# A change to a kernel

A Trainium2 kernel in raw Bass. Each change is traced through the code before it is run; then its result is given, and at the end why.

## The inputs

From the reference program:

~~~python
D_MODEL = 1024
BATCH = 1
SEQ = 2048
DEPTH = 1
CHUNK = 64
EPS = 1e-6
NEG = -1e30
A_HEADS = 8
A_KV_HEADS = 2
A_HEAD_DIM = 64
A_WINDOW = 128
A_WIN_CHUNKS = A_WINDOW // CHUNK
B_HEADS = 8
B_HEAD_DIM = 64
B_KV_RANK = 128
IDX_HEADS = 8
IDX_DIM = 64
TOPK_MAX = 256
Q_BLOCK = 128
REL_BUCKETS = 32
REL_MAX_DIST = 128
N_BIAS_HEADS = A_HEADS + B_HEADS
D_FF = ((-(-8 * D_MODEL // 3)) + 255) // 256 * 256
A_Q_W = A_HEADS * A_HEAD_DIM
A_KV_W = A_KV_HEADS * A_HEAD_DIM
B_Q_W = B_HEADS * B_HEAD_DIM
IDX_Q_W = IDX_HEADS * IDX_DIM
SPLITS = [A_Q_W, A_KV_W, A_KV_W, B_Q_W, B_KV_RANK, IDX_Q_W, IDX_DIM, IDX_HEADS, D_MODEL, D_MODEL]
D_IN = sum(SPLITS)
kernel_name = "hybrid_swa_sink_dsa_gated_trunk"
_drawn_inputs = setup_inputs
def setup_inputs(seed: int = 0) -> dict:
    key = jax.random.key(seed)
    ks = jax.random.split(key, 20)
    f32 = jnp.float32
    def nrm(k, shape, scale):
        return jax.random.normal(k, shape, f32) * scale
    def gain(k, shape):
        return 1.0 + 0.02 * jax.random.normal(k, shape, f32)
    return {
        "x": jax.random.normal(ks[0], (BATCH, SEQ, D_MODEL), f32),
        "norm1_g": gain(ks[1], (DEPTH, D_MODEL)),
        "w_in": nrm(ks[2], (DEPTH, D_MODEL, D_IN), D_MODEL ** -0.5),
        "rel_bias": nrm(ks[3], (REL_BUCKETS, N_BIAS_HEADS), 0.5),
        "sinks": nrm(ks[4], (DEPTH, A_HEADS), 0.5),
        "kv_norm_g": gain(ks[5], (DEPTH, B_KV_RANK)),
        "w_uk": nrm(ks[6], (DEPTH, B_KV_RANK, B_HEAD_DIM), B_KV_RANK ** -0.5),
        "w_uv": nrm(ks[7], (DEPTH, B_KV_RANK, B_HEAD_DIM), B_KV_RANK ** -0.5),
        "w_branch_a": nrm(ks[8], (DEPTH, A_Q_W, D_MODEL), A_Q_W ** -0.5),
        "w_branch_b": nrm(ks[9], (DEPTH, B_Q_W, D_MODEL), B_Q_W ** -0.5),
        "w_out": nrm(ks[10], (DEPTH, D_MODEL, D_MODEL), D_MODEL ** -0.5),
        "norm2_g": gain(ks[11], (DEPTH, D_MODEL)),
        "w_ffn_gate": nrm(ks[12], (DEPTH, D_MODEL, D_FF), D_MODEL ** -0.5),
        "w_ffn_up": nrm(ks[13], (DEPTH, D_MODEL, D_FF), D_MODEL ** -0.5),
        "w_ffn_down": nrm(ks[14], (DEPTH, D_FF, D_MODEL), D_FF ** -0.5),
        "norm_f_g": gain(ks[15], (D_MODEL,)),
    }
def setup_inputs(seed=0):
    import zlib
    import numpy as np
    out = dict(_drawn_inputs(seed))
    spreads = {}
    factors = {'norm1_g': 5.125, 'sinks': 8.0, 'kv_norm_g': 8.0, 'norm2_g': 3.851, 'norm_f_g': 2.862}
    for name, (base, spread) in spreads.items():
        noise = np.random.default_rng([zlib.crc32(name.encode()), seed]).standard_normal(out[name].shape)
        drawn = base * np.exp(spread * noise) if base else spread * noise
        out[name] = __import__('jax').numpy.asarray(drawn.astype(out[name].dtype))
    for name, factor in factors.items():
        out[name] = (out[name] * factor).astype(out[name].dtype)
    return out
~~~

## The kernel

This version passes the check below. Parts that the changes do not touch are left out, as marked.

~~~python
import numpy as np
import concourse.bass as bass
from concourse import mybir
from contextlib import ExitStack
P = 128
ROWS = 512
JT = ROWS // P
HEADS, HD = 8, 64
KVH = 2
NEG = -1e30
EPS = 1e-6
LOWEST = -3e38
# ... lines 13 to 19 left out
        self.known, self.seen, self.now = known, {}, {}
    def made(self, sem, key, by=1):
        self.now[sem.name] = self.now.get(sem.name, 0) + by
        self.seen[(sem.name, key)] = self.now[sem.name]
        return by
    def n(self, sem, key):
        return self.known.get((sem.name, key), 1)
def trunk_program(nc, io, known):
# ... lines 28 to 40 left out
    n, made = C.n, C.made
    w_in = io["w_in"][0]
    COL = dict(aq=0, ak=512, av=640, bq=768, lat=1280, iq=1408, ikw=1920, gate=1992)
    with ExitStack() as ctx:
        top = (nc.sbuf_base + 63) // 64 * 64
        place = [top]
        def at(name, shape, dt, offset):
            return nc.alloc_sbuf_tensor_at(name, shape, dt, offset=offset)
# ... lines 49 to 83 left out
        RS, ES = new("RS", [P, JT, HEADS], f32), new("ES", [P, JT, HEADS], f32)
        place[0] += (split_at - place[0]) % 512
        rO, r1, rQ, rM, r3 = region(8192), region(32768), region(16384), region(16384), region(32768)
# ... lines 87 to 111 left out
        RELB = at("RELB", [BUCKETS, 2 * HEADS], f32, r1 + 3072)
        FT16 = at("FT16", [HEADS, 2, FTW], f32, r1 + 4096)
        WU = at("WU", [P, 2 * HD + HD], f32, r1 + 8192)
# ... lines 115 to 118 left out
        QH = dict(a=at("QA", [P, HEADS, ROWS], f32r, rX), b=at("QB", [P, HEADS, ROWS], f32r, rM))
        TABA, TABB = (at(s, [P, HEADS, BAND], f32, rT + 8192 * i) for i, s in enumerate(("TABA", "TABB")))
# ... lines 121 to 126 left out
        XV = [at(f"XV{i}", [P, 4, P], f32, r3 + 8192 + 2048 * i) for i in range(2)]
        PThi = [at(f"PThi{i}", [P, 4, P], f32r, r3 + 16384 + 4096 * i) for i in range(3)]
# ... lines 129 to 134 stand in the diff
        MASK = at("MASK", [P, JT, SEQ], bf16, rK)
        OThi = [at(f"OThi{i}", [P, ET, ROWS], f32r, (r1, rQ)[i]) for i in range(2)]
# ... lines 137 to 142 left out
        NLV = at("NLV", [P, 4, P], f32, r1 + 14336)
        NPhi = [at(f"NPhi{i}", [P, 4, P], f32r, rT + 8192 + 4096 * i) for i in range(2)]
        NPlo = [at(f"NPlo{i}", [P, 4, P], f32r, rT + 10240 + 4096 * i) for i in range(2)]
        GFB = at("GFB", [P, D], f32, r3 + 12288)
# ... lines 147 to 149 left out
        MGhi, MGlo = at("MGhi", [P, KT, ROWS], f32r, r3), at("MGlo", [P, KT, ROWS], f32r, r3 + 16384)
        FFhi, FFlo = at("FFhi", [P, SLOTS, ROWS], f32r, r3), at("FFlo", [P, SLOTS, ROWS], f32r, r3 + 16384)
        BANK = [ctx.enter_context(nc.psum_tensor(f"BANK{i}", [P, ROWS], f32)) for i in range(4)]
        LP = [ctx.enter_context(nc.psum_tensor(f"LP{i}", [P, LGW], f32)) for i in range(2)]
        def sem(name):
            return ctx.enter_context(nc.semaphore(name))
# ... lines 156 to 184 left out
        masked, negmax, probs, values_done = sem("masked"), sem("negmax"), sem("probs"), sem("values_done")
        x_copied, sink_ready, sums_whole = sem("x_copied"), sem("sink_ready"), sem("sums_whole")
# ... lines 187 to 192 stand in the diff
        rows_added, rows_squared = sem("rows_added"), sem("rows_squared")
        rows_normed = [sem(f"rows_normed{i}") for i in range(2)]
# ... lines 195 to 204 left out
        PLACES = BANK + LOW4
        def bank(key):
            return PLACES[C.known.get(("place", key), 0)]
        def in_tiles(t):
            return t[:, :].rearrange("p (e q) -> p e q", e=4)
# ... lines 210 to 219 left out
        def weights(w, rows, c0, width=P):
            return w[rows[0] * P:(rows[-1] + 1) * P, c0:c0 + width].rearrange("(k p) c -> p k c", p=P)
        def proj_jobs(b, kind, tiles, width=P):
# ... lines 223 to 246 left out
        JOBS = [job for b in range(NB) for job in projections(b)] + [job for b in range(NB) for job in output_jobs(b)]
# ... lines 248 to 265 left out
        PAIRS = JT * HEADS // 2
        def kinds(b):
            return ("a", "b") if b == 0 else ("b",)
        def quads(b):
            return [(kind, q) for kind in kinds(b) for q in range(PAIRS // 2)]
# ... lines 271 to 273 left out
        def groups(b, kind, p):
            tiles = key_tiles(b, kind, p // 4)[0]
            return [list(range(t, min(t + 2, tiles))) for t in range(0, tiles, 2)]
# ... lines 277 to 280 left out
        def first_at(b, kind, p):
            return all_groups(b).index((kind, p, 0))
        def end_at(b, kind, p):
            return all_groups(b).index(last_group(b, kind, p)[1:])
        def quad_end(b, kind, q):
            return end_at(b, kind, 2 * q + 1)
# ... lines 287 to 303 left out
        def score_times(b):
            times = [first_at(b, "a", p) - 9 for p in range(PAIRS)] if b == 0 else []
            masks, ring, k = mask_times(b)[len(times):], 2 if b else 4, 0
            for p in range(PAIRS):
                for _, u, _ in pair_heads(b, "b", p):
                    for c, w in chunks_of(u):
                        count = len(halves(c, w))
                        for a in range(count):
                            late, soon = masks[k] - (3 if p else 2) - (count - 1 - a), masks[k] - 1
# ... lines 313 to 315 left out
        def exp_times(b):
            times = [first_at(b, "a", p) - 4 for p in range(PAIRS)] if b == 0 else []
            for p in range(PAIRS):
                i, count = first_at(b, "b", p), len(groups(b, "b", p))
                times += [i - (4 if count > 3 else 3), i - 2]
                if len(chunks_of(pair_heads(b, "b", p)[0][1])) > 1:
                    times += [i, i + (2 if count > 6 else 1)]
# ... lines 323 to 328 stand in the diff
        NEAR_FIRST = (1, 7, 13, -1, 5, 11, -1, 5)
        def near_after(q):
# ... lines 331 to 335 left out
        def pair_place(b, key):
            if b + 1 == NB or key[0] not in ("fg", "fu"):
                return None, None
            k = [key[2] in part for part in PARTS].index(True)
# ... lines 340 to 393 left out
        def _(sp):
# ... lines 395 to 398 left out
            def load_constants():
# ... lines 400 to 403 left out
                for i, (dst, src) in enumerate(consts):
                    made(const_in, i, 16)
                    sp.dma_start(dst, src, allow_slow_non_contiguous=True).then_inc(const_in, 16)
# ... lines 407 to 419 left out
            def spill(key):
                kind, b, m = key
                rows = slice(b * ROWS, (b + 1) * ROWS)
# ... lines 423 to 427 left out
                if kind == "ak":
                    sp.wait_ge(k_ready, n(k_ready, (b, "ak", 2 * KVH - 1)))
                    for i, src in enumerate((AKShi, AKSlo)):
                        made(ak_out, (b, i), 16)
                        sp.dma_start(io["akd"][i, :, :, rows], src[:, :, :].bitcast(f32)).then_inc(ak_out, 16)
# ... lines 433 to 437 left out
                if kind == "bq" and m == 1:
                    sp.wait_ge(k_ready, n(k_ready, (b, "kb", 0)))
                    for i, src in enumerate((KBShi, KBSlo)):
                        made(kb_out, (b, i), 16)
                        sp.dma_start(io["kbd"][i, :, rows], src[:, :].bitcast(f32)).then_inc(kb_out, 16)
# ... lines 443 to 470 left out
            def load_queries(b, kind, i):
                s, q = a_in if kind == "a" else b_in, QH[kind][:, 4 * i:4 * i + 4, :].bitcast(f32)
                made(s, (b, 3 + i), 16)
                sp.dma_start(q.rearrange("p (m s) r -> p m (s r)", s=2),
                             io["qsp"]["ab".index(kind), b, 2 * i:2 * i + 2].rearrange("m p c -> p m c")).then_inc(s, 16)
# ... lines 476 to 483 left out
            def load_near(b, q):
# ... lines 485 to 490 left out
                keys = slice(b * ROWS + (j - 1) * P, b * ROWS + (j + 1) * P)
# ... lines 492 to 503 left out
            def load_tables():
                for r in range(2):
                    sp.wait_ge(q_out[r], n(q_out[r], QUERIES[-2 + r]))
                sp.wait_ge(ak_out, n(ak_out, (NB - 1, 1)))
# ... lines 508 to 513 stand in the diff
                if t == 23:
                    sp.wait_ge(mask_ready, n(mask_ready, (0, JT - 1)))
                    sp.wait_ge(bank_full, n(bank_full, ("iwt", NB - 1)))
# ... lines 517 to 540 left out
            for i, (key, src) in enumerate(JOBS):
                k, width = src.shape[1], src.shape[2]
# ... lines 543 to 553 left out
                sp.dma_start(raw, src).then_inc(w_in_sem[i % 2], 16)
                if i == 1:
                    load_constants()
# ... lines 557 to 568 stand in the diff
                        load_scores(b + 1, key[2] // 2)
                    q = near_load(b, key)
# ... lines 571 to 577 left out
                    if key == ("fu", b, FT - 1):
                        sp.wait_ge(near_valued, n(near_valued, (b + 1, PAIRS - 1)))
# ... lines 580 to 589 left out
                if key == ("fg", b, LAST + 2):
                    sp.wait_ge(bank_full, n(bank_full, rows_job(("fd", PARTS[-2][0]), b, 1, len(PARTS[-2]) // 2 - 1, JT - 1)))
                    made(gf_in, b, 16)
                    sp.dma_start(GFB[:, :], io["norm_f_g"].partition_broadcast(P)).then_inc(gf_in, 16)
# ... lines 594 to 601 left out
        def _(pool):
            def attend(b, first_job):
# ... lines 604 to 627 left out
                def lower_near(i):
                    u = units(b, "a")[i]
                    nc.gpsimd.tensor_scalar(NM[:, i % 4, :], MX[:, i % 4, :], -1.0, None, ALU.mult).then_inc(negmax, made(negmax, u))
                def lower(i):
# ... lines 632 to 634 left out
                    if key_tiles(b, "b", u[2])[0] > 2:
                        least = nc.gpsimd.tensor_scalar(NMB[:, slot, 0:1], MXB[:, slot, 0:1], MXB[:, slot, 1:2], -1.0, ALU.max, ALU.mult)
                    else:
                        least = nc.gpsimd.tensor_scalar(NMB[:, slot, 0:1], MXB[:, slot, 1:2], -1.0, None, ALU.mult)
                    least.then_inc(negmax, made(negmax, u))
                def split_low(e):
# ... lines 641 to 646 stand in the diff
                    steps = sum(len(chunks_of(v)) for v in units(b, "b")[:i + 1])
                    lower_times.append(mask_times(b)[(PAIRS if b == 0 else 0) + steps - 1])
# ... lines 649 to 651 left out
                for k, t in zip([p for p in range(PAIRS) for _ in range(2 * len(chunks_of(pair_heads(b, "b", p)[0][1])))],
                                mask_times(b)[-sum(2 * len(chunks_of(pair_heads(b, "b", p)[0][1])) for p in range(PAIRS)):]):
                    if k == len(combine_times):
                        combine_times.append(t - 2)
                if b == 0:
                    pool.wait_ge(taba_ready, HEADS)
                else:
                    pool.wait_ge(near_scored, n(near_scored, (b, PAIRS // 2 - 1)))
                pool.wait_ge(tabb_in, n(tabb_in, b))
                pool.wait_ge(mask_ready, n(mask_ready, (b, JT - 1)))
                if b == 0:
                    pool.wait_ge(ident_in, 16)
# ... lines 664 to 670 stand in the diff
                            add_sink(u)
                            lower_near(u)
                    while combined[0] < PAIRS and combine_times[combined[0]] <= i:
# ... lines 674 to 676 left out
                    while lowered[0] < len(lower_times) and lower_times[lowered[0]] <= i:
                        lower(lowered[0])
                        lowered[0] += 1
# ... lines 680 to 685 stand in the diff
                src = JOBS[i][1]
                k, width = (src.shape[1], src.shape[2]) if src.shape[2] <= P else (SLOTS, P)
# ... lines 688 to 692 left out
                nc.gpsimd.tensor_scalar(hi, raw, 1.0, 1.0, ALU.mult, ALU.mult).then_inc(w_hi, 1)
                pool.wait_ge(w_hi, i + 1)
                nc.gpsimd.tensor_tensor(lo, raw, hi.bitcast(f32), ALU.subtract).then_inc(w_split, 1)
            def near_norm(b, q):
                j, hs = q // 2, slice(4 * (q % 2), 4 * (q % 2) + 4)
                pool.wait_ge(near_inverted, n(near_inverted, (b, q)))
                nc.gpsimd.tensor_tensor(NLG[q % 2][:, :, :], NLG[q % 2][:, :, :], RS[:, j, hs].unsqueeze(2).to_broadcast([P, 4, BAND]),
                                        ALU.mult).then_inc(near_normed, made(near_normed, (b, q)))
# ... lines 701 to 717 left out
        def _(pe):
            rings = dict(bank=[(0,), (1,), (2,), (3,)], pair=[(0,), (1,), (2,)], values=[(0,)], trans=[(1,), (2,), (3,)],
                         low=[(4,), (5,), (6,), (7,)], logits=[(4, 5), (6, 7)], near_scores=[(4, 5)], near_turn=[(6,)],
# ... lines 721 to 723 left out
            def take(kind, sem_, key, use):
                places = rings[kind][taken[kind] % len(rings[kind])]
                taken[kind] += 1
                for done, what in [owner[i] for i in places[0:1] + tuple(i for i in places[1:] if owner.get(i) != owner.get(places[0]))
                                   if i in owner]:
                    pe.wait_ge(done, n(done, what))
                for i in places:
                    owner[i] = (sem_, key)
                C.seen[("place", use)] = places[0]
                return PLACES[places[0]] if len(places) == 1 else LP[places[0] // 2 % 2]
# ... lines 734 to 737 left out
            def job(mhi, mlo, release, ready=None, todo=None, owed=0, beside=None, ring="bank"):
                i = job_no[0]
                key, src = JOBS[i]
# ... lines 741 to 754 left out
            def branch(b, m, s, beside=None):
                i = job_no[0]
                job_no[0] += 1
                hi, lo = (w[i % 2][:, :, :].rearrange("p (k s) c -> p k (s c)", k=ET) for w in (WHI, WLO))
                for c in range(2):
                    dst = take("bank" if m or s else "low", *((m_split, (b, m + c)) if s else (gated, (b, m + c, s))),
                               ("br", b, m + c, s))
                    if c == 0:
                        pe.wait_ge(w_split, i + 1)
                    for e in range(ET):
                        if m + c == 0:
                            pe.wait_ge(os_ready[s], n(os_ready[s], (b, e)))
                        if beside is not None:
                            beside(c * ET + e)
                        last = three(dst[:, :], hi[:, e, c * P:(c + 1) * P], lo[:, e, c * P:(c + 1) * P], OThi[s][:, e, :],
                                     OTlo[s][:, e, :], e == 0, e == ET - 1)
                    last.then_inc(bank_full, made(bank_full, ("br", b, m + c, s)))
            def rows(stage, b, shi, slo, part, ready, beside=iter(()), between=None):
                for half in range(D // ROWS):
                    dst = [take("bank" if half else "low", rows_added, (b, stage, half, j), (*stage, b, half, j)) for j in range(JT)]
                    count = len(part) // 2 - (2 if half and between else 0)
# ... lines 776 to 792 left out
                    if count < len(part) // 2:
                        i = job_no[0]
                        job_no[0] += 2
                        for q, j in [(count, 0), (count, 1), (count + 1, 0), (count + 1, 1),
                                     (count, 2), (count, 3), (count + 1, 2), (count + 1, 3)]:
                            if j == 0:
                                pe.wait_ge(w_split, i + 1 + q - count)
# ... lines 800 to 897 left out
            def attend(b):
# ... lines 899 to 928 left out
                def transposes(kind, p, g):
                    grp = groups(b, kind, p)[g]
                    dst = in_tiles(take("trans", pt_ready, (b, kind, p, g), (b, kind, p, g)))
# ... lines 932 to 939 left out
                    last.then_inc(trans_full, made(trans_full, (b, kind, p, g)))
                def values(kind, p, g):
# ... lines 942 to 948 stand in the diff
                    r = (n(pt_hi, key) - 1) % 3
                    pe.wait_ge(pt_ready, n(pt_ready, key))
                    for e, t in enumerate(groups(b, kind, p)[g]):
# ... lines 952 to 957 left out
                def turn_back(kind, q):
                    dst = take("trans", o_ready, (b, kind, q), ("x", b, kind, q))
                    pe.wait_ge(x_copied, n(x_copied, (b, kind, q)))
                    for h in range(4):
                        last = nc.tensor.matmul(dst[:, h * HD:(h + 1) * HD], XV[q % 2][:, h, :], FOLD[:, :], start=True, stop=True,
# ... lines 963 to 979 left out
                for i in range(-2, len(seq)):
                    if 0 <= i + 2 < len(seq):
                        transposes(*seq[i + 2])
                    for _ in range(due(score_times(b), i)):
# ... lines 984 to 990 stand in the diff
                            out_transposes(kind, q // 2)
                def tail(s):
                    if s == 1:
# ... lines 994 to 1000 stand in the diff
                    if since == 0:
                        dst = take("near_scores", near_masked, (b, q), ("near s", b, q))
# ... lines 1003 to 1009 left out
                    for p, turn_after, value_after in ((2 * q, turn, value), (2 * q + 1, turn_next, near_last(q))):
                        if since == turn_after:
                            dst = in_tiles(take("near_turn", near_ready, (b, p), ("near t", b, p)))
# ... lines 1013 to 1094 left out
        def _(act):
# ... lines 1096 to 1117 left out
            for dst, src in consts:
                act.dma_start(dst, src, allow_slow_non_contiguous=True).then_inc(const_first, 16)
# ... lines 1120 to 1155 left out
            def attend(b):
                def exps():
                    for p in range(PAIRS) if b == 0 else ():
# ... lines 1159 to 1165 left out
                        for e in (e0, e0 + 1):
                            lg = LGA[i % 4][:, e * BAND:e * BAND + w]
                            last = nc.scalar.activation(lg, lg, ACT.Exp, bias=NM[:, i % 4, e:e + 1],
                                                        accum_out=RS[:, j, h0 + e:h0 + e + 1])
                        last.then_inc(probs, made(probs, (b, "a", p)))
                        yield
                    for p in range(PAIRS):
# ... lines 1173 to 1175 left out
                        if b and p == 0:
                            act.wait_ge(near_kept, n(near_kept, (b, PAIRS // 2 - 1)))
                        for s in range(len(chunks_of(heads[0][1]))):
                            for i, u, _ in heads:
# ... lines 1180 to 1183 left out
                                nc.scalar.activation(lg, lg, ACT.Exp, bias=NMB[:, slot, 0:1],
                                                     accum_out=(ES if s else RS)[:, j, h0:h0 + 1]).then_inc(probs, made(probs, (u, s)))
# ... lines 1186 to 1193 stand in the diff
                    ot = OTA if kind == "a" else OTB
                    act.wait_ge(trans_full, n(trans_full, ("on", b, kind, j)))
                    nc.scalar.copy(ot[:, :, j * P:(j + 1) * P], trans(("on", b, kind, j))[:, :, :]
                                   ).then_inc(ot_ready, made(ot_ready, (b, kind, j)))
# ... lines 1198 to 1200 left out
                for i in range(FIRST, len(seq) + AFTER):
                    if i == 0:
                        yield
                    if 0 <= i < len(seq):
                        key = (b,) + seq[i]
                        r, w = (n(pt_hi, key) - 1) % 3, 2 * len(groups(*key[0:3])[key[3]])
                        act.wait_ge(trans_full, n(trans_full, key))
# ... lines 1208 to 1214 stand in the diff
                    for kind, q in quads(b):
                        if i == quad_end(b, kind, q) + 2:
# ... lines 1217 to 1227 left out
            def split_head(b, s, e):
                if b and (s, e) == (0, 0):
                    act.wait_ge(near_kept, n(near_kept, (b, PAIRS // 2 - 1)))
                nc.scalar.copy(OThi[s][:, e, :], (OTA, OTB)[s][:, e, :]).then_inc(oh_ready, made(oh_ready, (b, s, e)))
            def near(b, part_no, h):
                for q in NEAR[part_no] if b < NB else ():
# ... lines 1234 to 1242 left out
                    for p, after in ((2 * q, near_after(q)[1]), (2 * q + 1, near_after(q)[3])):
                        if since == after:
# ... lines 1245 to 1247 left out
                            nc.scalar.copy(NPhi[p % 2][:, :, :], in_tiles(bank(("near t", b, p)))).then_inc(near_hi, made(near_hi, (b, p)))
# ... lines 1249 to 1296 left out
            def project(b):
                rows = slice(b * ROWS, (b + 1) * ROWS)
# ... lines 1299 to 1304 left out
                if b == 0:
                    for s in range(2):
                        bk = full(("ft", s))
                        nc.scalar.copy(FT16[:, s, :], bk[0:HEADS, 0:FTW]).then_inc(ftab_ready, made(ftab_ready, s))
                    act.wait_ge(const_in, n(const_in, 6))
                    nc.scalar.copy(WUKhi[:, :], WU[:, 0:2 * HD]).then_inc(wu_hi, 1)
                    nc.scalar.copy(WUVhi[:, :], WU[:, 2 * HD:3 * HD]).then_inc(wu_hi, 1)
# ... lines 1312 to 1314 left out
                for s in range(2):
                    nc.scalar.copy(KIhi[s * HD:(s + 1) * HD, rows], bk[0:HD, :]).then_inc(k_hi, made(k_hi, (b, "ki", s)))
                act.wait_ge(k_ready, n(k_ready, (b, "ki", 1)))
                nc.scalar.mul(IWT[:, :], bk[HD:HD + HEADS, :], HEADS ** -0.5).then_inc(kw_ready, made(kw_ready, b))
                bk = full(("lat", b, 0))
                nc.scalar.copy(LT[:, :], bk[:, :]).then_inc(lat_ready, made(lat_ready, (b, 0)))
                nc.scalar.activation(LSQ[:, :], bk[:, :], ACT.Square).then_inc(sq_ready, made(sq_ready, (b, "kv", 0)))
                todo = relus(b)
                for s, (kind, m) in enumerate(SECOND):
                    if kind == "av":
                        bk = full(("av", b, 0))
                        nc.scalar.copy(VAT[:, :], bk[:, :]).then_inc(vat_ready, made(vat_ready, b))
                        root((b, "kv"))
                    elif kind == "ak":
                        bk = full(("ak", b, 0))
                        nc.scalar.copy(KAT[:, :], bk[:, :]).then_inc(kat_ready, made(kat_ready, b))
# ... lines 1331 to 1352 left out
                    if s == 2:
                        act.wait_ge(lat_norm, n(lat_norm, b))
                        nc.scalar.copy(LThi[:, :], LT[:, :]).then_inc(lat_hi, made(lat_hi, b))
                    if s == KVSLOT:
# ... lines 1357 to 1359 left out
                        nc.scalar.copy(KBShi[:, :], bk[:, :]).then_inc(k_hi, made(k_hi, (b, "kb", 0)))
# ... lines 1361 to 1377 left out
            for b in range(NB):
# ... lines 1379 to 1383 left out
                def look(phase, part=None, at_=0):
                    for _ in range(search_slots(phase, part, at_)):
# ... lines 1386 to 1393 stand in the diff
                for m in range(KT):
                    act.wait_ge(merged, n(merged, (b, m)))
# ... lines 1396 to 1400 left out
                    nc.scalar.copy(MGhi[:, m, :], bank(("br", b, m, 1))[:, :]).then_inc(m_hi, made(m_hi, (b, m)))
# ... lines 1402 to 1451 left out
                for part_no, part in enumerate(PARTS):
                    for i in part:
# ... lines 1454 to 1461 left out
                        nc.scalar.copy(FFhi[:, i - part[0], :], bank(("fu", b, i))[:, :]).then_inc(ff_hi, made(ff_hi, (b, i)))
# ... lines 1463 to 1485 left out
        def _(dve):
# ... lines 1487 to 1510 left out
            def q_heads(b, kind, m):
                bk = full((kind, b, m))
                dst = Q[:, 2 * m:2 * m + 2, :] if kind == "iq" else QS[QUERIES.index((kind, b, m)) % 2]
                for s in range(2):
# ... lines 1515 to 1517 left out
                    nc.vector.scalar_tensor_tensor(dst[o, s, :], bk[r, :], SCALE, dst[r, s, :].bitcast(f32),
                                                   ALU.mult, ALU.subtract).then_inc(q_ready, made(q_ready, (b, kind, m, s)))
# ... lines 1520 to 1523 left out
            def search(b):
                js = searched(b)
                own, others = search_halves(b)
# ... lines 1527 to 1534 left out
                def count(some, threshold, op):
# ... lines 1536 to 1543 left out
                dve.wait_ge(topk_step, count(own, lambda j: 0.0, ALU.is_ge))
                if len(js) > 2:
                    yield
                dve.wait_ge(topk_step, count(others, lambda j: 0.0, ALU.is_ge))
# ... lines 1548 to 1576 left out
                dve.wait_ge(topk_step, count(others, lambda j: THR[:, j:j + 1].bitcast(f32), ALU.is_gt))
# ... lines 1578 to 1605 left out
            def attend(b):
                def masks():
# ... lines 1608 to 1624 left out
                    for p in range(PAIRS):
                        if p == 2 * ring // 3:
                            if b:
                                dve.wait_ge(near_kept, n(near_kept, (b, PAIRS // 2 - 1)))
                            else:
                                dve.wait_ge(trans_full, n(trans_full, last_group(b, "a", PAIRS - 1)))
# ... lines 1631 to 1651 left out
                def scale_heads(kind, q):
                    j, row = q // 2, kinds(b).index(kind) * JT + q // 2
                    hs = slice(4 * (q % 2), 4 * (q % 2) + 4)
# ... lines 1655 to 1658 left out
                    x = trans(("x", b, kind, q)).rearrange("p e q -> p (e q)")[:, 0:4 * HD].rearrange("p (h d) -> p h d", h=4)
                    dve.wait_ge(inverted, n(inverted, (b, kind, q)))
                    nc.vector.tensor_tensor(ON[j % 2][:, hs, :], x, RS[:, j, hs].unsqueeze(2).to_broadcast([P, 4, HD]), ALU.mult
                                            ).then_inc(o_ready, made(o_ready, (b, kind, q)))
                def invert(kind, q):
                    j, hs = q // 2, slice(4 * (q % 2), 4 * (q % 2) + 4)
# ... lines 1665 to 1670 stand in the diff
                                            ).then_inc(os_ready[1], made(os_ready[1], (b, e)))
                seq = all_groups(b)
                maxima = masks()
                for i in range(FIRST, len(seq) + AFTER):
                    if i == -2:
                        yield
                    if 0 <= i < len(seq):
                        key = (b,) + seq[i]
                        r, w = (n(pt_hi, key) - 1) % 3, 2 * len(groups(*key[0:3])[key[3]])
                        dve.wait_ge(pt_hi, n(pt_hi, key))
                        nc.vector.tensor_tensor(PTlo[r][:, 0:w, :], trans(key)[:, 0:w, :], PThi[r][:, 0:w, :].bitcast(f32),
                                                ALU.subtract).then_inc(pt_ready, made(pt_ready, key))
# ... lines 1683 to 1692 stand in the diff
                for q in NEAR[part_no] if b < NB else ():
                    j, g, since = q // 2, q % 2, h - NEAR_FIRST[q]
                    hs = slice(4 * g, 4 * g + 4)
                    if since == 1:
# ... lines 1697 to 1699 left out
                        for i in range(4):
                            last = nc.vector.tensor_tensor_reduce(
                                NLG[q % 2][:, i, :], logits(("near s", b, q))[:, i * BAND:(i + 1) * BAND], TABA[:, 4 * g + i, :], 1.0,
                                SINK[:, 4 * g + i:4 * g + i + 1], ALU.add, ALU.max, MX[:, q % 2, i:i + 1])
# ... lines 1704 to 1706 left out
                        nc.vector.tensor_scalar(NM[:, q % 2, :], MX[:, q % 2, :], -1.0, None, ALU.mult
# ... lines 1708 to 1714 left out
                    if since == near_sums(q):
# ... lines 1716 to 1719 left out
                        nc.vector.reciprocal(RS[:, j, hs], RS[:, j, hs]).then_inc(near_inverted, made(near_inverted, (b, q)))
                    if since == near_last(q) + 1:
                        dve.wait_ge(near_copied, n(near_copied, (b, q)))
                        x = bank(("near v", b, q))[0:HD, :].rearrange("d (e s r) -> d e s r", e=2, s=2)
                        low = NLV[0:HD, :, :].rearrange("d (e s) r -> d e s r", s=2)
# ... lines 1725 to 1728 left out
            def sums(b):
                for _, j, h, c, w in score_units(b):
# ... lines 1731 to 1748 left out
                    if h == HEADS - 1 and c + w == top:
                        dve.wait_ge(score_added, n(score_added, key))
                        nc.vector.memset(scores_at(b, j)[0:HD, top - HD:top], NEG).then_inc(score_ready, made(score_ready, (b, j)))
                    yield
            early = search(0)
            def project(b):
                for k in range(KT):
                    bk = bank(("xt", b, k))
                    dve.wait_ge(h_hi, n(h_hi, (b, 0, k)))
                    nc.vector.scalar_tensor_tensor(HTlo[:, k, :], bk[:, :], G1[:, k:k + 1], HThi[:, k, :].bitcast(f32),
                                                   ALU.mult, ALU.subtract).then_inc(h_split, made(h_split, (b, 0, k)))
                if b == 0:
                    dve.wait_ge(const_in, n(const_in, 6))
                    dve.wait_ge(wu_hi, 2)
                    nc.vector.tensor_tensor(WUKlo[:, :], WU[:, 0:2 * HD], WUKhi[:, :].bitcast(f32), ALU.subtract).then_inc(wu_ready, 1)
# ... lines 1764 to 1768 left out
                rows = slice(b * ROWS, (b + 1) * ROWS)
# ... lines 1770 to 1773 left out
                if b == 0:
                    for j in range(TK):
# ... lines 1776 to 1778 left out
                        nc.vector.memset(MASK0[0:HD, j, w - HD:w], -NEG).then_inc(topk_step, 1)
# ... lines 1780 to 1782 left out
                for s, (kind, m) in enumerate(SECOND):
# ... lines 1784 to 1828 left out
                    if b + 1 == NB and s == len(SECOND) - 2:
                        dve.wait_ge(tab_in, 16)
                        for h in range(HEADS):
                            nc.vector.tensor_tensor(TABA[:, h, :], TABA[:, h, :], BANDM[:, :], ALU.add).then_inc(taba_ready, 1)
# ... lines 1833 to 1846 left out
            for b in range(NB):
                if b == 0:
                    dve.wait_ge(sc_out, n(sc_out, (NB - 1, JT - 1)))
                    dve.wait_ge(taba_ready, HEADS)
# ... lines 1851 to 1866 left out
                for m, s in BRANCHES:
# ... lines 1868 to 1879 left out
                    nc.vector.tensor_tensor(bk[:, :], bk[:, :], GL[:, m % 2, s, :], ALU.mult).then_inc(gated, made(gated, (b, m, s)))
                    dve.wait_ge(gated, n(gated, (b, m, s)))
                    nc.vector.tensor_tensor(bk[:, :], bk[:, :], M1[:, m % 2, :], ALU.add).then_inc(merged, made(merged, (b, m)))
# ... lines 1883 to 1996 left out
def build(nc, shapes, known):
    f32 = mybir.dt.float32
    io = {name: nc.dram_tensor(f"in_{name}", shape, f32, kind="ExternalInput").ap() for name, shape in shapes.items()}
    io["out"] = nc.dram_tensor("out_0", shapes["x"], f32, kind="ExternalOutput").ap()
    io["ft"] = nc.dram_tensor("ft", (2 * HEADS, P, FTW), f32).ap()
    seq, d = shapes["x"][1:]
    blocks, tiles = seq // ROWS, seq // P
    io["gates"] = nc.dram_tensor("gates", (blocks, 2 * d // P, P, ROWS), f32).ap()
    io["qsp"] = nc.dram_tensor("qsp", (2, blocks, HEADS // 2, P, 2 * ROWS), f32).ap()
    io["akd"] = nc.dram_tensor("akd", (2, P, KVH, seq), f32).ap()
# ... lines 2007 to 2012 stand in the diff
    import concourse.bacc as bacc
    from concourse.bass_utils import run_bass_kernel_spmd
    arrays = {name: np.ascontiguousarray(inputs[name]) for name in _INS}
# ... lines 2016 to 2022 left out
~~~

## The check

Each version is built for the chip and then run in the instruction-level simulator with its race detector on. The run must end, and the outputs must be finite and agree with the reference within bounds. A version can fail by a data race, a semaphore race, a deadlock, NaN or inf, wrong values, a read of memory that it has not written, or a refusal by the build. The simulator fills memory that was never written with NaN and refuses most reads of bytes that still belong to an earlier tile. The race detector takes semaphore waits and drains, with what follows from them, as order. Queue order serves between TensorE's matmuls and transposes, except in the row-tile case below; on another engine it does not order a compute instruction's write after an earlier compute instruction's read, whatever the distance. It also counts as data races, when nothing orders them, two engines on one PSUM bank and 32-partition quadrant, reads included; two matmuls from different row tiles of one tiling mode into one bank and quadrant; and two Pool instructions in which different Q7 cores both read or both write the same 16 partitions, the cores being counted from each operand's start partition. A wait on an engine's compute instruction covers its earlier compute instructions. Most reads of SBUF or PSUM bytes last written under another tensor's name are refused, padding included.

## Change 1, to the kernel above

~~~diff
--- before.py
+++ after.py
@@ -129,6 +129,8 @@
         PTlo = [at(f"PTlo{i}", [P, 4, P], f32r, r3 + 18432 + 4096 * i) for i in range(3)]
         ON = [at(f"ON{i}", [P, HEADS, HD], f32, r3 + 28672 + 2048 * i) for i in range(2)]
         OTB = at("OTB", [P, ET, ROWS], f32, r3)
+        XZ = [at(f"XZ{i}", [P, 2, P], f32, r3 + 28672 + 1024 * i) for i in range(2)]
+        RR = [at(f"RR{i}", [P, 2, P], f32, r3 + 30720 + 1024 * i) for i in range(2)]
         SCD = at("SCD", [P, JT, SEQ], f32, rX)
         EQD = at("EQD", [P, JT, 2 * SEQ], bf16, rX)
         CSD = at("CSD", [P, SEQ], f32, rX + 32768)
@@ -187,6 +189,8 @@
         inverted, fold_set = sem("inverted"), sem("fold_set")
         pt_hi, pt_ready = sem("pt_hi"), sem("pt_ready")
         o_step, o_ready, ot_ready = sem("o_step"), sem("o_ready"), sem("ot_ready")
+        sum_out, o_added, o_scaled, o_folded, o_last = (sem(s) for s in ("sum_out", "o_added", "o_scaled", "o_folded", "o_last"))
+        sum_in, x_shifted = [sem(f"sum_in{i}") for i in range(2)], [sem(f"x_shifted{i}") for i in range(2)]
         oh_ready, os_ready = sem("oh_ready"), [sem(f"os_ready{s}") for s in range(2)]
         gated, merged, m_hi, m_split = sem("gated"), sem("merged"), sem("m_hi"), sem("m_split")
         silu_ready, ff_ready, ff_hi, ff_split = (sem(s) for s in ("silu_ready", "ff_ready", "ff_hi", "ff_split"))
@@ -323,6 +327,12 @@
             return rising(times)
         def due(times, i):
             return sum(t == i for t in times)
+        LASTQ = PAIRS // 2 - 1
+        def sums_at(b, kind, q):
+            if b == 0:
+                return quad_end(b, kind, q) + 2
+            count = len(groups(b, kind, 2 * q + 1))
+            return first_at(b, kind, 2 * q + 1) + (4 if count > 6 else 3 if count > 4 else 1)
         FIRST = -9
         AFTER = 10
         NEAR = [(0, 1, 2), (3, 4, 5), (6, 7)]
@@ -508,6 +518,34 @@
                 sp.wait_ge(ftab_out, 256)
                 load_table(0, TABA, tab_in, 0)
                 load_table(1, TABB, tabb_in, 0)
+            def hand_sums(b, q):
+                j, g = q // 2, q % 2
+                sp.wait_ge(inverted, n(inverted, (b, "b", q)))
+                made(sum_out, (b, q), 16)
+                sp.dma_start(io["rsd"][b, j, 4 * g:4 * g + 4, :].rearrange("h r -> r h"), RS[:, j, 4 * g:4 * g + 4],
+                             allow_slow_non_contiguous=True).then_inc(sum_out, 16)
+            def load_sums(b, q):
+                j, g = q // 2, q % 2
+                sp.wait_ge(sum_out, n(sum_out, (b, q)))
+                if q >= 2:
+                    sp.wait_ge(o_scaled, n(o_scaled, (b, q - 2)))
+                made(sum_in[q % 2], (b, q), 32)
+                for s in range(2):
+                    sp.dma_start(RR[q % 2][s * HD:(s + 1) * HD, :, :],
+                                 io["rsd"][b, j, 4 * g:4 * g + 4, :].rearrange("(e s) r -> s e r", s=2)[s].partition_broadcast(HD)
+                                 ).then_inc(sum_in[q % 2], 16)
+            def shift_halves(b, q):
+                sp.wait_ge(x_copied, n(x_copied, (b, "b", q)))
+                if q >= 2:
+                    sp.wait_ge(o_scaled, n(o_scaled, (b, q - 2)))
+                made(x_shifted[q % 2], (b, q), 64)
+                j, g = q // 2, q % 2
+                for s in range(2):
+                    own, other = (XV[q % 2][i * HD:(i + 1) * HD, :, :].rearrange("d (e s) r -> d e s r", s=2)[:, :, s, :]
+                                  for i in (s, 1 - s))
+                    r = slice(s * HD, (s + 1) * HD)
+                    sp.dma_start(XZ[q % 2][r, :, :], other).then_inc(x_shifted[q % 2], 16)
+                    sp.dma_start(OTB[r, 2 * g:2 * g + 2, j * P:(j + 1) * P], own).then_inc(x_shifted[q % 2], 16)
             def first_attention(t):
                 if t == 22:
                     load_tables()
@@ -557,12 +595,22 @@
                 b = key[2] if key[0] == "fd" else key[1]
                 LAST = PARTS[-1][0]
                 if key == ("br", b, 1, 1):
+                    for q in range(LASTQ - 1) if b else ():
+                        hand_sums(b, q)
+                        load_sums(b, q)
+                        shift_halves(b, q)
                     last = units(b, "b")[-1]
                     sp.wait_ge(masked, n(masked, (last, chunks_of(last)[-1][0])))
                     for m in range(2):
                         for s in range(2):
                             made(gate_first[m][s], b, 16)
                             sp.dma_start(GL[:, m, s, :], io["gates"][b, s * KT + m]).then_inc(gate_first[m][s], 16)
+                    if b:
+                        hand_sums(b, LASTQ - 1)
+                        load_sums(b, LASTQ - 1)
+                        shift_halves(b, LASTQ - 1)
+                        hand_sums(b, LASTQ)
+                        load_sums(b, LASTQ)
                 if b + 1 < NB:
                     if key[0] == "br" and key[3] and key[2] < KT:
                         sp.wait_ge(bank_full, n(bank_full, ("br", b, 0, 0)))
@@ -641,6 +689,14 @@
                     pool.wait_ge(oh_ready, n(oh_ready, (b, 0, e)))
                     nc.gpsimd.tensor_tensor(OTlo[0][:, e, :], OTA[:, e, :], OThi[0][:, e, :].bitcast(f32), ALU.subtract
                                             ).then_inc(os_ready[0], made(os_ready[0], (b, e)))
+                def fold(q):
+                    j, g, s = q // 2, q % 2, q % 2
+                    pool.wait_ge(x_shifted[s], n(x_shifted[s], (b, q)))
+                    o = OTB[:, 2 * g:2 * g + 2, j * P:(j + 1) * P]
+                    nc.gpsimd.tensor_tensor(XZ[s][:, :, :], XZ[s][:, :, :], o, ALU.add).then_inc(o_added, made(o_added, (b, q)))
+                    pool.wait_ge(o_added, n(o_added, (b, q)))
+                    pool.wait_ge(sum_in[s], n(sum_in[s], (b, q)))
+                    nc.gpsimd.tensor_tensor(o, XZ[s][:, :, :], RR[s][:, :, :], ALU.mult).then_inc(o_scaled, made(o_scaled, (b, q)))
                 lowered = [0]
                 lower_times = []
                 for i, u in enumerate(units(b, "b")):
@@ -664,7 +720,7 @@
                     nc.gpsimd.tensor_tensor(FOLD[:, :], IDENT[:, 0:HD], IDENT[:, HD:P], ALU.add).then_inc(fold_set, 1)
                 for i in range(FIRST, len(all_groups(b)) + AFTER):
                     for kind, q in quads(b):
-                        if i == quad_end(b, kind, q):
+                        if i == (sums_at(b, kind, q) - 1 if b else quad_end(b, kind, q)):
                             whole_sums(kind, q)
                     for u in range(PAIRS // 2):
                         if b == 0 and i == first_at(b, "a", 2 * u + 1) - 6:
@@ -680,6 +736,9 @@
                         if lowered[0] == len(lower_times):
                             split(first_job)
                             split(first_job + 1)
+                    for q in range(LASTQ) if b else ():
+                        if i == quad_end(b, "b", q) + 5:
+                            fold(q)
                     if 0 <= i - end_at(b, "b", free) - 2 < ET:
                         split_low(i - end_at(b, "b", free) - 2)
             def split(i):
@@ -942,7 +1001,8 @@
                     key = (b, kind, p, g)
                     tiles, first = key_tiles(b, kind, p // 4)
                     if g == 0 and p % 2 == 0:
-                        values.bank = take("values", x_copied, (b, kind, p // 2), ("v", b, kind, p // 2))
+                        kept = (o_folded, b) if b and p // 2 == LASTQ else (x_copied, (b, kind, p // 2))
+                        values.bank = take("values", *kept, ("v", b, kind, p // 2))
                         if kind == "b" and p == 0:
                             pe.wait_ge(vb_in, n(vb_in, b))
                     dst = values.bank[:, p % 2 * 2 * P:(p % 2 + 1) * 2 * P]
@@ -984,7 +1044,7 @@
                         next(scores)
                     if i >= 0:
                         values(*seq[i])
-                    for kind, q in quads(b):
+                    for kind, q in quads(b) if b == 0 else ():
                         if i == quad_end(b, kind, q) + 1:
                             turn_back(kind, q)
                         if q % 2 and i == quad_end(b, kind, q) + 5:
@@ -994,7 +1054,7 @@
                         turn_back("b", PAIRS // 2 - 1)
                     if s == 4:
                         out_transposes("b", JT - 1)
-                branch(b, 0, 0, tail)
+                branch(b, 0, 0, None if b else tail)
             def near(b, part_no, h):
                 for q in NEAR[part_no] if b < NB else ():
                     j, g, since = q // 2, q % 2, h - NEAR_FIRST[q]
@@ -1186,8 +1246,14 @@
                                 yield
                 def x_copy(kind, q):
                     act.wait_ge(values_done, n(values_done, last_group(b, kind, 2 * q + 1)))
-                    if quads(b).index((kind, q)) >= 2:
+                    if b and q >= 2:
+                        act.wait_ge(o_added, n(o_added, (b, q - 2)))
+                    elif b == 0 and quads(b).index((kind, q)) >= 2:
                         act.wait_ge(trans_full, n(trans_full, ("x", b) + quads(b)[quads(b).index((kind, q)) - 2]))
+                    if b and q == LASTQ:
+                        nc.scalar.copy(XV[q % 2][0:HD, :, :], in_tiles(BANK[0])[HD:P, :, :]
+                                       ).then_inc(x_copied, made(x_copied, (b, kind, q)))
+                        return
                     nc.scalar.copy(XV[q % 2][:, :, :].rearrange("p h q -> p (h q)"), BANK[0][:, :]
                                    ).then_inc(x_copied, made(x_copied, (b, kind, q)))
                 def out_copy(kind, j):
@@ -1208,7 +1274,7 @@
                         if i >= 3:
                             act.wait_ge(values_done, n(values_done, (b,) + seq[i - 3]))
                         nc.scalar.copy(PThi[r][:, 0:w, :], trans(key)[:, 0:w, :]).then_inc(pt_hi, made(pt_hi, key))
-                    for q in range(1, PAIRS // 2, 2):
+                    for q in range(1, PAIRS // 2, 2) if b == 0 else ():
                         for kind in kinds(b):
                             if i == quad_end(b, kind, q) + 8:
                                 out_copy(kind, q // 2)
@@ -1386,8 +1452,13 @@
                         next(found, None)
                 for _ in ahead[0]:
                     pass
-                act.wait_ge(ot_ready, n(ot_ready, (b, "b", JT - 1)))
+                if b == 0:
+                    act.wait_ge(ot_ready, n(ot_ready, (b, "b", JT - 1)))
                 for e in range(ET):
+                    if b and e == 0:
+                        act.wait_ge(o_scaled, n(o_scaled, (b, LASTQ - 1)))
+                    if b and e == 2:
+                        act.wait_ge(o_last, n(o_last, b))
                     split_head(b, 1, e)
                 if b:
                     closing(b - 1)
@@ -1665,6 +1736,18 @@
                     if kind == "a" or len(chunks_of(units(b, "b")[4 * q])) > 1:
                         dve.wait_ge(sums_whole, n(sums_whole, (b, kind, q)))
                     nc.vector.reciprocal(RS[:, j, hs], RS[:, j, hs]).then_inc(inverted, made(inverted, (b, kind, q)))
+                def fold_last():
+                    s, rows = LASTQ % 2, slice((JT - 1) * P, JT * P)
+                    dve.wait_ge(x_copied, n(x_copied, (b, "b", LASTQ)))
+                    x = BANK[0][0:HD, :].rearrange("d (e s r) -> d e s r", e=2, s=2)
+                    low = XV[s][0:HD, :, :].rearrange("d (e s) r -> d e s r", s=2)
+                    for i in range(2):
+                        last = nc.vector.tensor_tensor(OTB[i * HD:(i + 1) * HD, 2:4, rows], x[:, :, i, :], low[:, :, i, :], ALU.add)
+                    last.then_inc(o_folded, made(o_folded, b))
+                    dve.wait_ge(o_folded, n(o_folded, b))
+                    dve.wait_ge(sum_in[s], n(sum_in[s], (b, LASTQ)))
+                    nc.vector.tensor_tensor(OTB[:, 2:4, rows], OTB[:, 2:4, rows], RR[s][:, :, :], ALU.mult
+                                            ).then_inc(o_last, made(o_last, b))
                 def split_low(e):
                     dve.wait_ge(oh_ready, n(oh_ready, (b, 1, e)))
                     nc.vector.tensor_tensor(OTlo[1][:, e, :], OTB[:, e, :], OThi[1][:, e, :].bitcast(f32), ALU.subtract
@@ -1683,10 +1766,12 @@
                     for _ in range(due(mask_times(b), i)):
                         next(maxima)
                     for kind, q in quads(b):
-                        if i == quad_end(b, kind, q) + 2:
+                        if i == sums_at(b, kind, q):
                             invert(kind, q)
-                        if i == quad_end(b, kind, q) + 3:
+                        if b == 0 and i == quad_end(b, kind, q) + 3:
                             scale_heads(kind, q)
+                if b:
+                    fold_last()
                 for e in range(ET):
                     split_low(e)
             def near(b, part_no, h):
@@ -2007,6 +2092,7 @@
     io["vad"] = nc.dram_tensor("vad", (P, tiles, KVH * P), f32).ap()
     io["kbd"] = nc.dram_tensor("kbd", (2, P, seq), f32).ap()
     io["vbd"] = nc.dram_tensor("vbd", (P, tiles, P), f32).ap()
+    io["rsd"] = nc.dram_tensor("rsd", (blocks, JT, HEADS, P), f32).ap()
     io["scd"] = nc.dram_tensor("scd", (blocks, JT, P, seq), f32).ap()
     return trunk_program(nc, io, known)
 def kernel(**inputs):
~~~

### Trace

1. Hunks in order.
- New SBUF names XZ (r3+28672, 2×1024 B) and RR (r3+30720, 2×1024 B), over the bytes of ON.
- Nine semaphores: sum_out, o_added, o_scaled, o_folded, o_last, sum_in[2], x_shifted[2].
- LASTQ = 7 and `sums_at`.
- SP functions `hand_sums`, `load_sums`, `shift_halves`, called at job ("br", b, 1, 1) for b>0.
- Pool `fold(q)` for q 0..6, with `whole_sums` moved to `sums_at - 1`.
- PE: BANK[0] owner for q=7 becomes o_folded; `turn_back`, `out_transposes` and `tail` stay for b=0 only.
- ACT: `x_copy` waits o_added, with a half copy for q=7; `out_copy` b=0 only; the ot_ready wait is split.
- DVE: `fold_last`, earlier `invert`, `scale_heads` b=0 only.
- DRAM tensor rsd.

2. Layout. OTB is r3..r3+8192, XV is r3+8192..12288, and the PThi/PTlo triples end at r3+28672. XZ ends at 30720 and RR at 32768, the end of r3 (32768 B). ON is now touched only in block 0, XZ and RR only for b>0. FFlo and MGlo (r3+16384..32768) overlap both. Could the RR write of (b,0) meet PE reads of FFlo of b-1? `load_sums` waits sum_out, which follows inverted(b,0). DVE did that invert at first_at(1)+1, after waiting pt_hi for that group, and pt_hi follows trans_full, a PE instruction later in the PE queue than the fd matmuls. Ordered by the chain of waits.

3. Arithmetic. XV holds [half, head, row]; head = (e,s). For target partitions s*64.., `own` is XV half s and `other` is half 1-s, both for heads of that s: [64,2,128] each. Their sum is the sum of both halves, which FOLD formed before, and it lands at partition s*64+d of chunk e, the layout the old transposed ON gave. RR gets rsd[b,j,4g:4g+4] as "(e s) r -> s e r", [2,128] broadcast to 64 partitions, matching head (e,s). rsd is written "r h" from RS[:, j, 4g:4g+4], after the reciprocal. Values agree.

4. Does the earlier `invert` outrun the exps? Its only printed wait is sums_whole, and only for more than one chunk. Block 1, j=0: 5 tiles, 3 groups, so a single chunk would take no wait; time first_at(p)+1. Its exps are at first_at-3 and first_at-2. DVE has waited pt_hi of group first_at(p) by then, whose transposes read the exponentials of that pair; ACT's earlier instructions are covered. Two chunks, 8 groups: exps at -4, -2, 0, +2, `whole_sums` at +3, invert at +4. For 5 or 6 groups: exps end at +1, whole at +2, invert at +3. The inner waits of `whole_sums` are left out; the schedule leaves them satisfiable.

5. Semaphores. sum_out: each hand is waited before the next, one DMA in flight. sum_in[q%2] gains 32 by two DMAs; the wait needs both. The next use, q+2, waits o_scaled(q), behind Pool's wait on sum_in(q). The Trainium skill's DMA page warns of two in-flight DMAs sharing a count; here the full sum of the set is waited and sets never overlap. x_shifted gains 64 from four DMAs, same guard. Across blocks, q=6 is consumed by Pool before o_scaled(b,6), which ACT waits; q=7 by DVE itself before o_last.

6. Buffer reuse. XV[q%2] is overwritten by `x_copy` q: it waits o_added(q-2), and Pool issued that add after x_shifted(q-2), so the DMA reads of XV have landed. x_copy(7) waits o_added(5). XZ and RR are rewritten after o_scaled(q-2), the multiply being their last reader. In `fold`, the multiply overwrites `o`, which the add read; `pool.wait_ge(o_added...)` sits between. All Pool operands start at partition 0, so each core stays on its own partitions.

7. q=7. ACT copies BANK[0][64:128] to XV[1][0:64]; DVE waits x_copied, then reads BANK[0][0:64] and XV[1][0:64], one PSUM input. Outputs start at partitions 0 and 64, columns e 2:4 of the last tile, disjoint from q=6 (e 0:2). The multiply waits o_folded and sum_in[1]; its two SBUF inputs both start in quadrant 0. PE takes BANK[0] again only after o_folded through the owner entry. ACT splits e=0,1 after o_scaled(6), which covers all earlier Pool folds, and e=2,3 after o_last. OTB's DMA-written bytes are all rewritten under the same name.

8. Deadlock: SP order. In job ("br", b, 1, 1), SP serves q=0..5, then waits masked(last), then gates, then q=6 and 7. Were this job loaded only after Pool splits first_job, fold(0) would hang Pool. BRANCHES and the job keys are left out; the existing masked wait there would be pointless unless the job is loaded before attention ends, and two jobs are split inside attention, so it reads as first_job+1. Its raw load precedes these waits.

9. Deadlock: fold(6) against masked(last). Block 3: pairs have 8 groups, fold(6) at quad_end(6)+5 = first_at(15)-4. Pool stops there until SP has masked(last). What does the last mask need from Pool? `combine_times` is the pair's first mask time minus 2. Head 0's two chunks must be masked before its exp at -4, so that combine is at about -8 or before, earlier. Head 0's lower comes no later than -4 and stands before `fold` in the Pool loop. Head 1's lower may be stuck behind, but only its exps, the first at -2, use it; its mask must come earlier than that exp. DVE and ACT therefore reach the last mask, SP moves on, inverted(6) was done at first_at(13)+4, and fold(6) completes. Block 2: fold(6) at first_at(15)-2; block 1: at first_at(15). Both are later still. Exact mask times are left out, so some doubt stays here.

10. Other cycles. x_copy(q) at quad_end(q)+2 waits fold(q-2) at quad_end(q-2)+5, at least one quad (six or more groups) earlier, less three. fold(q) waits x_copy(q) three steps before. fold(5) needs no masked(last). The final loop index, len+9, covers fold(6). All edges point back in time.

11. Removed work. For b>0 no o_ready, ot_ready or "x"/"on" trans_full is made. Printed waits on them are all guarded: x_copy's branch, the loop around ACT's `out_copy`, `if b == 0` before ot_ready, PE's quads loop, tail None. `beside is not None` accepts None. RS is rewritten by the next block's near exps only after o_last, which follows sum_out(7) through sum_in. MGhi/MGlo follow merged, behind os_ready[1]. That closes the late overlaps.

12. Legality. DMAs move SBUF and DRAM only, never PSUM; the scattered rsd write carries the slow-access flag. Nine more semaphores count against the 256 on the core, of which some are reserved; the total cannot be formed.

13. Weighing. No fault found. The riskiest new access is Pool's fold(6) sitting behind SP's masked wait, closed by combine and lower preceding `fold` in time; next is the XV rewrite, closed by `act.wait_ge(o_added, n(o_added, (b, q - 2)))`. The forecast is a pass, with deadlock as the leading alternative.

Verdict before the run: it passes the check (chance of passing: 77 in 100).

### Result

The version passed the check. It also gave the right result on a Trainium2 chip.

## Why change 1 passed

A near version failed with a data race:

~~~text
RaceCondition: Serialization hazard (Pool instruction with Q7 core 4 reading SBUF partitions 64-79 then Pool instruction with Q7 core 0 reading SBUF partitions 64-79): the earlier instruction is Pool instruction #551 and engine Pool is only synchronized with Pool instructions through #548 when the current instruction issues; two Q7 cores both reading, or both writing, the same 16 SBUF partitions at the same time can corrupt data and hang the Pool engine (seen on trn2 hardware). Make the Pool engine wait for the earlier instruction's completion before it issues the current one.
Earlier instruction:
[cut]
~~~

From that version to this one:

~~~diff
--- before.py
+++ after.py
@@ -539,8 +539,12 @@
                 if q >= 2:
                     sp.wait_ge(o_scaled, n(o_scaled, (b, q - 2)))
-                made(x_shifted[q % 2], (b, q), 32)
+                made(x_shifted[q % 2], (b, q), 64)
+                j, g = q // 2, q % 2
                 for s in range(2):
-                    src = XV[q % 2][(1 - s) * HD:(2 - s) * HD, :, :].rearrange("d (e s) r -> d e s r", s=2)[:, :, s, :]
-                    sp.dma_start(XZ[q % 2][s * HD:(s + 1) * HD, :, :], src).then_inc(x_shifted[q % 2], 16)
+                    own, other = (XV[q % 2][i * HD:(i + 1) * HD, :, :].rearrange("d (e s) r -> d e s r", s=2)[:, :, s, :]
+                                  for i in (s, 1 - s))
+                    r = slice(s * HD, (s + 1) * HD)
+                    sp.dma_start(XZ[q % 2][r, :, :], other).then_inc(x_shifted[q % 2], 16)
+                    sp.dma_start(OTB[r, 2 * g:2 * g + 2, j * P:(j + 1) * P], own).then_inc(x_shifted[q % 2], 16)
             def first_attention(t):
                 if t == 22:
@@ -689,13 +693,9 @@
                     j, g, s = q // 2, q % 2, q % 2
                     pool.wait_ge(x_shifted[s], n(x_shifted[s], (b, q)))
-                    for i in range(2):
-                        r = slice(i * HD, (i + 1) * HD)
-                        kept = XV[s][r, :, :].rearrange("d (e s) r -> d e s r", s=2)[:, :, i, :]
-                        last = nc.gpsimd.tensor_tensor(XZ[s][r, :, :], XZ[s][r, :, :], kept, ALU.add)
-                    last.then_inc(o_added, made(o_added, (b, q)))
+                    o = OTB[:, 2 * g:2 * g + 2, j * P:(j + 1) * P]
+                    nc.gpsimd.tensor_tensor(XZ[s][:, :, :], XZ[s][:, :, :], o, ALU.add).then_inc(o_added, made(o_added, (b, q)))
                     pool.wait_ge(o_added, n(o_added, (b, q)))
                     pool.wait_ge(sum_in[s], n(sum_in[s], (b, q)))
-                    nc.gpsimd.tensor_tensor(OTB[:, 2 * g:2 * g + 2, j * P:(j + 1) * P], XZ[s][:, :, :], RR[s][:, :, :], ALU.mult
-                                            ).then_inc(o_scaled, made(o_scaled, (b, q)))
+                    nc.gpsimd.tensor_tensor(o, XZ[s][:, :, :], RR[s][:, :, :], ALU.mult).then_inc(o_scaled, made(o_scaled, (b, q)))
                 lowered = [0]
                 lower_times = []
~~~

The likeliest break was `fold` on Pool: source halves lie at partitions 0 and 64, and the sums of the heads with s = 0 must land at partitions 0-63, those with s = 1 at 64-127. The passing version has SP move `other` to `XZ` and `own` to `OTB`, so Pool's operands `XZ[s][:, :, :]`, `o` and `RR[s][:, :, :]` all span 128 partitions from 0. Core 4 then always serves 64-79, and no neighbouring full-width Pool instruction gives those partitions to another core.

The near version added by halves, with `r = slice(i * HD, (i + 1) * HD)`. For i = 1 the operands start at partition 64, so core 0 reads 64-79. The i = 0 add covers only 0-63 and cannot be the partner. Likely the pair is an earlier full-width Pool instruction, #551, whose core 4 reads 64-79, and the i = 1 add. Pool was synchronized only through #548. The message's current instruction is cut.

The rule comes from the message and the check's statement: cores are counted from each operand's start partition. The message reports the hazard as seen on trn2 hardware. The added `OTB` transfers raise the increment from 32 to 64, and `pool.wait_ge(x_shifted[s], ...)` covers all four.

The trace in hindsight. The forecast was right. Step 6 decided it: "All Pool operands start at partition 0, so each core stays on its own partitions."

Step 9, "Block 3: pairs have 8 groups", is false as worded: tile j has 13 + j key tiles, so pairs of j = 0 and 1 have 7 groups and those of j = 2 and 3 have 8. Pair 14, which it used, has 8, so first_at(15)-4 stands. Step 2's "first_at(1)+1" holds for block 1 only: by `sums_at`, pair 1 has 5 groups in block 2 and 7 in block 3, so the invert comes at +3 and +4 there, which is later and leaves the order intact.

Step 8 guessed the job order, the job keys being left out; step 9's "about -8" and step 4's single-chunk claim rest on left-out helpers. The pass settles steps 8 and 9's deadlock doubt for the simulator, and the separate chip run also ended right.

To carry over. When elementwise work on partition halves moves to Pool, check each operand's start partition against neighbouring Pool instructions: a start of 64 beside a full-width operand, both read or both written, puts two Q7 cores on the same 16 partitions unless a wait or an explicit drain separates them.
